# A change to a kernel

A Trainium2 kernel in Tile. Each change is traced through the code before it is run; then its result is given, and at the end why.

## The inputs

From the reference program:

~~~python
D_MODEL = 1024
BATCH = 1
SEQ = 256
DEPTH = 2
N_A_LAYERS = DEPTH // 2
N_B_LAYERS = DEPTH - N_A_LAYERS
CONV_WIDTH = 31
FOX_HEADS = 16
FOX_HEAD_DIM = D_MODEL // FOX_HEADS
MEM_LEN = 256
MEM_HEADS = 4
MEM_HEAD_DIM = D_MODEL // MEM_HEADS
D_FF = 4 * D_MODEL
Q_BLOCK = 128
RMS_EPS = 1e-6
LN_EPS = 1e-5
DEPTH_2 = 1
GLA_HEADS = 4
GLA_DK = D_MODEL // 16
GLA_DV = D_MODEL // 8
GLA_LOWRANK = 16
GLA_TAU = 16.0
GLA_CHUNK = 64
MOBA_HEADS = 4
MOBA_DH = 128
MOBA_BLOCK = 256
MOBA_TOPK = 3
MOBA_QCHUNK = 32
NUM_BUCKETS = 32
MAX_DISTANCE = 128
MAX_EXACT = NUM_BUCKETS // 2
D_FF_2 = 2816
FFN_RES = 0.5
EPS = 1e-6
N_MOD = 9
GLA_QK_W = GLA_HEADS * GLA_DK
GLA_V_W = GLA_HEADS * GLA_DV
MOBA_W = MOBA_HEADS * MOBA_DH
IN_SIZES = (GLA_QK_W, GLA_QK_W, GLA_V_W, GLA_LOWRANK, GLA_V_W, MOBA_W, MOBA_W, MOBA_W, D_MODEL, D_MODEL)
IN_WIDTH = sum(IN_SIZES)
_drawn_inputs = setup_inputs
def setup_inputs(seed=0):
    out = dict(first_inputs(seed))
    for name, value in second_inputs(seed + 1).items():
        if name != "x":
            out[name + "_2"] = value
    return out
def setup_inputs(seed=0):
    import zlib
    import numpy as np
    out = dict(_drawn_inputs(seed))
    spreads = {}
    factors = {'norm_mix_g': 2.958,
     'norm_mem_g': 8.0,
     'norm_memsrc_g': 8.0,
     'conv_pw1_b': 7.222,
     'conv_dw_b': 3.766,
     'conv_ln_g': 2.925,
     'conv_ln_b': 8.0,
     'kv_norm_g': 5.936,
     'b_ada_2': 6.522,
     'norm_ff1_2': 7.2,
     'norm_mix_2': 4.668,
     'b_gla_lr_2': 8.0,
     'gla_norm_2': 8.0,
     'rel_bias_2': 4.323,
     'norm_ff2_2': 7.532}
    for name, (base, spread) in spreads.items():
        noise = np.random.default_rng([zlib.crc32(name.encode()), seed]).standard_normal(out[name].shape)
        drawn = base * np.exp(spread * noise) if base else spread * noise
        out[name] = __import__('jax').numpy.asarray(drawn.astype(out[name].dtype))
    for name, factor in factors.items():
        out[name] = (out[name] * factor).astype(out[name].dtype)
    return out
~~~

## The kernel

This version passes the check below. Parts that the changes do not touch are left out, as marked.

~~~python
import math
from contextlib import ExitStack
import numpy as np
import concourse.bass as bass
import concourse.tile as tile
from concourse import mybir
F32 = mybir.dt.float32
F32R = mybir.dt.float32r
BF16 = mybir.dt.bfloat16
U8 = mybir.dt.uint8
AF = mybir.ActivationFunctionType
ALU = mybir.AluOpType
AX = mybir.AxisListType
PSUM = bass.MemoryType.PSUM
P = 128
S = 256
D = 1024
# ... lines 18 to 23 left out
ADA = 9
# ... lines 25 to 36 left out
def plan():
    L = []
    def ws(tag, w, l, cols):
# ... lines 40 to 195 left out
def consts():
    i = np.arange(P)
    ident = np.eye(P, dtype=np.float32)
# ... lines 199 to 230 left out
class Stream:
# ... lines 232 to 255 left out
    def _hs(self):
        kind, n = self.items[self.ph]
        if kind == "w":
            t = self.k.whp.tile([P, 2048], F32R, tag="wh", name="wh")
            self.k.nc.scalar.activation(t, self.raw[self.ph], AF.Copy)
            self.h[n] = t
        self.ph += 1
    def _ls(self):
        kind, n = self.items[self.pl]
        r = self.raw.pop(self.pl)
        if kind == "w":
            t = self.k.wlp.tile([P, 2048], F32R, tag="wl", name="wl")
            e = self.k.nc.gpsimd if self.pool_l[0] <= n < self.pool_l[1] else self.k.nc.vector
            e.tensor_tensor(t, r, self.h[n].bitcast(F32), op=ALU.subtract)
# ... lines 270 to 273 left out
    def pump(self, c, ha, la):
        def upto(x):
            return self.pos[min(x, self.n - 1)] + 1
        while self.ph < upto(c + ha):
            while self.pd <= self.ph:
                while self.pd >= self.pl + RAWB:
# ... lines 280 to 282 left out
        while self.pl < upto(c + la):
            self._ls()
        while self.pd < min(len(self.items), self.pl + RAWB):
            self._dma()
    def next(self, tag, ha=None, la=None):
        c = self.cur
        assert BIG[c][1] == tag, (BIG[c], tag)
# ... lines 290 to 296 stand in the diff
        self.stop, self.done = stop, False
    def vec(self, n, j=None):
        o, w = VEC[n]
        return self.vecs[:, o:o + w] if j is None else self.vecs[:, o + j:o + j + 1]
    def mm3(self, ps, terms):
        n = len(terms)
        for t, (lh, ll, rh, rl) in enumerate(terms):
            self.nc.tensor.matmul(ps, lh, rh, start=(t == 0), stop=False)
            self.nc.tensor.matmul(ps, lh, rl, start=False, stop=False)
            self.nc.tensor.matmul(ps, ll, rh, start=False, stop=(t == n - 1))
# ... lines 307 to 317 stand in the diff
                ps = self.psp.tile([P, 2, S], F32, tag="ps", name="ps")
                res.append(ps)
            self.mm3(ps[:, n % 2, :], [(wh[:, n, k], wl[:, n, k], h[:, k, :], l[:, k, :])
                                       for k in range(nk)])
        return res[0] if nt == 2 else res
    def new_acc(self):
        return [[self.accp.tile([P, 512], F32, tag="acc", name="acc") for _ in range(2)]
                for _ in range(2)]
    def as_mm(self, acc, T, half, wh, wl, j, h, l, first, last):
        nc = self.nc
        o = slice(half * 512, half * 512 + 512)
        ts = slice(T * P, T * P + P)
        nc.tensor.matmul(acc[T][half], h[:, ts], wh[:, j, o], start=first, stop=False)
        nc.tensor.matmul(acc[T][half], h[:, ts], wl[:, j, o], start=False, stop=False)
        nc.tensor.matmul(acc[T][half], l[:, ts], wh[:, j, o], start=False, stop=last)
    def as_full(self, acc, tag, hl2, first, last=False):
        wh, wl = self.S.next(tag)
        wh = wh.rearrange("p (j n) -> p j n", j=2)
        wl = wl.rearrange("p (j n) -> p j n", j=2)
        for j in range(2):
            for T in range(2):
# ... lines 339 to 362 stand in the diff
        g.tensor_tensor(out, out, self.mhalf[:, :n], op=ALU.pow)
# ... lines 364 to 395 stand in the diff
        return h, l
    def fpair(self):
        return (self.fp.tile([P, 2, S], F32R, tag="fh", name="fh"),
                self.fp.tile([P, 2, S], F32R, tag="fl", name="fl"))
    def split(self, hl, src):
        self.nc.scalar.activation(hl[0], src, AF.Copy)
        self.nc.vector.tensor_tensor(hl[1], src, hl[0].bitcast(F32), op=ALU.subtract)
    def kts(self, hl):
        h, l = hl
        return [(h[:, k, :], l[:, k, :]) for k in range(h.shape[1])]
    def ada_step(self, n, r):
        nc = self.nc
        v, q = divmod(n, 4)
        v = ADA_ORDER[v]
        if q == 0:
            self.ada_acc = self.adap.tile([P, D], F32, tag="acc_ada", name="acc_ada")
            nc.gpsimd.memset(self.ada_acc, 0.0)
            nc.sync.dma_start(self.ada_acc[0:1, :], self.i["b_ada"][:, v * D:(v + 1) * D])
        a = self.ada_acc
        for j in range(2):
            nc.vector.scalar_tensor_tensor(a, r[:, j * D:(j + 1) * D], self.cact[:, 2 * q + j:2 * q + j + 1], a,
                                           op0=ALU.mult, op1=ALU.add)
        if q == 3:
            self.ada_ready.append((v, a))
    def ada_finish(self):
        nc = self.nc
        while self.ada_ready:
            v, a = self.ada_ready.pop(0)
            if v % 3 == 2:
                g = a
                for half in range(2):
                    ps = self.psp.tile([P, 512], F32, tag="ps", name="psg")
                    nc.tensor.matmul(ps, self.ones, a[:, half * 512:half * 512 + 512], start=True, stop=True)
                    nc.scalar.activation(g[:, half * 512:half * 512 + 512], ps, AF.Copy,
                                         scale=1.0 if v == 5 else 0.5)
                self.gate[v // 3] = g
            else:
                ps = self.psp.tile([P, 8], F32, tag="ps", name="psc")
# ... lines 434 to 436 left out
                c = self.cols[:, v, :]
                if v % 3 == 0:
                    nc.vector.tensor_copy(c, ps)
                else:
                    nc.vector.scalar_tensor_tensor(c, ps, 1.0, self.vec(("n1", "nm", "n2")[v // 3]),
                                                   op0=ALU.add, op1=ALU.mult)
    def build(self):
        nc, tc = self.nc, self.tc
        with ExitStack() as ctx:
            E = ctx.enter_context
            self.cp = E(tc.tile_pool(name="cp", bufs=1))
            self.rawp = E(tc.tile_pool(name="rawp", bufs=RAWB))
            self.whp = E(tc.tile_pool(name="whp", bufs=WB))
            self.wlp = E(tc.tile_pool(name="wlp", bufs=WB))
            self.wk = E(tc.tile_pool(name="wk", bufs=2))
            self.t2 = E(tc.tile_pool(name="t2", bufs=5))
            self.setp = E(tc.tile_pool(name="setp", bufs=3))
            self.kvp = E(tc.tile_pool(name="kvp", bufs=4))
            self.accp = E(tc.tile_pool(name="accp", bufs=4, space=PSUM))
            self.psp = E(tc.tile_pool(name="psp", bufs=3, space=PSUM))
            dr = E(tc.tile_pool(name="dr", bufs=1, space=bass.MemoryType.DRAM))
            self.skew = [dr.tile([P, 384], F32, name=f"skew{h}") for h in range(4)]
            self.cvp = E(tc.tile_pool(name="cvp", bufs=1, space=PSUM))
# ... lines 460 to 463 left out
            n1 = [n for n, e in enumerate(BIG) if e[1] == ("mq", 0, 0)][0]
            nx = [n for n, e in enumerate(BIG) if e[1] == ("gu", 1, 0)][0]
            ny = [n for n, e in enumerate(BIG) if e[1] == (("dn", 1), 10)][0]
            nz = [n for n, e in enumerate(BIG) if e[1] == ("gq",)][0]
            at = [n1 + (nx - 4 - n1) * q // 28 for q in range(28)] + [nx + (ny - 4 - nx) * q // 4 for q in range(4)] \
                + [nz + 3 * q for q in range(4)]
# ... lines 470 to 475 stand in the diff
                self.conv(c0)
            self.adap = E(tc.tile_pool(name="adap", bufs=2))
            with ExitStack() as c1:
                self.block1(c1)
            if not self.done:
                self.block2()
            if self.stop:
                for T in range(2):
                    nc.sync.dma_start(self.out[T * P:(T + 1) * P, :], self.X[:, T, :])
    def at(self, name):
        if self.stop == name:
            self.done = True
        return self.done
    def start(self):
        nc, cp = self.nc, self.cp
        self.X = cp.tile([P, 2, D], F32, name="X")
        cst = cp.tile([P, 128 + 384 + 256 + 16], F32, name="cst")
        self.vecs = cp.tile([P, NVEC], F32, name="vecs")
        nc.sync.dma_start(self.X[:, 0, :], self.i["x"][0:P, :])
        nc.sync.dma_start(cst, self.i["cst"])
        nc.sync.dma_start(self.X[:, 1, :], self.i["x"][P:2 * P, :])
        nc.sync.dma_start(self.vecs, self.i["vec"])
        self.ident = cst[:, 0:128]
# ... lines 499 to 505 left out
        self.cols = cp.tile([P, ADA, 8], F32, name="cols")
        self.cact = cp.tile([P, 8], F32, name="cact")
        nc.scalar.activation(self.cact, self.vec("c"), AF.Silu)
    def block1(self, c1):
        nc, tc = self.nc, self.tc
        if self.at("conv"):
            return
        self.fp = c1.enter_context(tc.tile_pool(name="fp", bufs=3))
        self.att = c1.enter_context(tc.tile_pool(name="att", bufs=2))
        self.mem(0)
        if self.at("mem0"):
            return
        self.ff(0)
        if self.at("ff0"):
            return
        self.fox()
        if self.at("fox"):
            return
        self.mem(1)
        if self.at("mem1"):
# ... lines 526 to 529 left out
    def mem_chunk(self, l, which, i):
        nc = self.nc
        ps = self.ws(("mk" if which == "k" else "mv", l, i), self.memT[l])
        if (l, which) not in self.KV:
            self.KV[l, which] = self.kvp.tile([P, 8, S], F32, tag="kv", name="kv")
        kv = self.KV[l, which]
        if which == "k":
            nc.scalar.activation(kv[:, 2 * i:2 * i + 2, :], ps, AF.Copy)
        else:
            vt = self.t2.tile([P, 2, S], F32, tag="t2", name="vt")
            nc.scalar.activation(vt, ps, AF.Copy)
            pt = self.psp.tile([P, 2, S], F32, tag="ps", name="pt")
# ... lines 542 to 550 left out
    def conv(self, cc):
        nc, tc = self.nc, self.tc
        cvp = cc.enter_context(tc.tile_pool(name="conv", bufs=1))
# ... lines 554 to 556 left out
        mt = self.kvp.tile([P, 8, S], F32, tag="kv", name="mem")
# ... lines 558 to 566 left out
        xn = [self.wk.tile([P, D], F32, tag="xn", name="xn") for _ in range(2)]
        for T in range(2):
# ... lines 569 to 573 left out
        bp2 = self.wk.tile([P, D], F32, tag="xn", name="bp2")
# ... lines 575 to 604 left out
        self.S.pool_l = (3, 18)
        for i in range(8):
            ps = self.ws(("pw1", i), A)
            sg = self.t2.tile([P, S], F32, tag="t2", name="sg")
# ... lines 609 to 620 left out
        def ln_tr(upto):
            nonlocal trs
            while trs < upto:
                f = trs
                for T in range(2):
                    nc.tensor.transpose(lnp[T][f // 4][:, (f % 4) * P:(f % 4 + 1) * P],
                                        Y[:, f, T * P:(T + 1) * P], self.ident)
# ... lines 628 to 631 left out
        for q in range(8 + FILL["ln"]):
# ... lines 633 to 636 left out
            if lnp is None:
                lnp = self.new_acc()
# ... lines 639 to 643 left out
        r2 = cvp.tile([P, 2], F32, name="r2")
        yn = [self.wk.tile([P, D], F32, tag="xn", name="yn") for _ in range(2)]
        for T in range(2):
            nc.vector.bn_aggr(mv[:, T, :], bst[:, T])
            nc.gpsimd.tensor_scalar(r2[:, T:T + 1], mv[:, T, 1:2], LN_EPS, None, op0=ALU.add)
            nc.gpsimd.tensor_tensor(r2[:, T:T + 1], r2[:, T:T + 1], self.mhalf[:, 0:1], op=ALU.pow)
            for half in range(2):
                nc.vector.tensor_scalar(yn[T][:, half * 512:half * 512 + 512], lnp[T][half], mv[:, T, 0:1],
                                        r2[:, T:T + 1], op0=ALU.subtract, op1=ALU.mult)
        B = self.new_set()
        for b in range(4):
            pt = self.psp.tile([P, 2, S], F32, tag="ps", name="pt")
            for j in range(2):
                for T in range(2):
                    nc.tensor.transpose(pt[:, j, T * P:(T + 1) * P], yn[T][:, (2 * b + j) * P:(2 * b + j + 1) * P],
                                        self.ident)
            s = self.t2.tile([P, 2, S], F32, tag="t2", name="s")
            for j in range(2):
                k = 2 * b + j
                nc.scalar.activation(s[:, j, :], pt[:, j, :], AF.Silu, scale=self.vec("lng", k),
                                     bias=self.vec("lnb", k))
            nc.vector.tensor_copy(B[0][:, 2 * b:2 * b + 2, :], s)
            nc.vector.tensor_tensor(B[1][:, 2 * b:2 * b + 2, :], s, B[0][:, 2 * b:2 * b + 2, :].bitcast(F32),
                                    op=ALU.subtract)
        acc = self.new_acc()
        self.as_gemm(acc, "pw2", 4, self.kts(B), *self.resid_feed(acc, "mem0", "mem0"))
    def feed_pair(self, src, outs, bs=range(4)):
        nc = self.nc
        for b in bs:
            pt = self.psp.tile([P, 2, S], F32, tag="ps", name="pt")
            for j in range(2):
                for T in range(2):
                    nc.tensor.transpose(pt[:, j, T * P:(T + 1) * P], src[T][:, (2 * b + j) * P:(2 * b + j + 1) * P],
                                        self.ident)
            for (h, l), g in outs:
# ... lines 679 to 684 stand in the diff
        for c in range(n - 2):
            self.as_full(acc, (tag, c), kt[2 * c:2 * c + 2], c == 0)
        self.as_pair(acc, [(tag, n - 2), (tag, n - 1)], kt[2 * n - 4:], n == 2, done, feed)
    def resid_feed(self, acc, *gains):
        nc = self.nc
        ss = self.wk.tile([P, 2], F32, tag="ss", name="ss")
        self.rr = self.wk.tile([P, 2], F32, tag="rr", name="rr")
        rr = self.rr
        outs = []
        seen = {}
        for g in gains:
            if g not in seen:
                seen[g] = self.new_set()
                outs.append((seen[g], self.vec(g)))
        self.hl = [o[0] for o in outs]
# ... lines 700 to 708 stand in the diff
        return done, feed
    def mem(self, l):
        nc = self.nc
# ... lines 712 to 719 stand in the diff
            ps = self.ws(("mq", l, i), hl)
            qt = self.t2.tile([P, 2, S], F32, tag="t2", name="qt")
            nc.scalar.activation(qt, ps, AF.Copy)
            st["q", i] = qt
        def scores(i):
            ps = self.psp.tile([P, 2, S], F32, tag="ps", name="sps")
            qt = st.pop(("q", i))
# ... lines 727 to 731 left out
            nc.vector.reduce_max(m[:, 0:2], ps, axis=AX.X)
            nc.vector.tensor_tensor(m[:, 2:4], m[:, 0:2], sc[:, 2:4], op=ALU.mult)
            p = self.t2.tile([P, 2, S], F32, tag="t2", name="p")
            for T in range(2):
                nc.scalar.activation(p[:, T, :], ps[:, T, :], AF.Exp, scale=sc[:, T:T + 1],
                                     bias=m[:, 2 + T:3 + T], accum_out=m[:, 4 + T:5 + T])
            nc.vector.reciprocal(m[:, 6:8], m[:, 4:6])
            for T in range(2):
                nc.vector.tensor_scalar(p[:, T, :], p[:, T, :], m[:, 6 + T:7 + T], None, op0=ALU.mult)
            st["p", i] = p
        def av(i):
            p = st.pop(("p", i))
            pt = self.psp.tile([P, 2, S], F32, tag="ps", name="ptp")
            for t in range(2):
                for T in range(2):
                    nc.tensor.transpose(pt[:, t, T * P:(T + 1) * P], p[:, T, t * P:(t + 1) * P], self.ident)
            pT = self.t2.tile([P, 2, S], F32, tag="t2", name="pT")
            nc.scalar.activation(pT, pt, AF.Copy)
            ps = self.cvp.tile([P, 2, S], F32, tag="cv", name="ops")
            for d in range(2):
                for t in range(2):
                    nc.tensor.matmul(ps[:, d, :], V[:, 4 * t + i, d * P:(d + 1) * P], pT[:, t, :],
                                     start=(t == 0), stop=(t == 1))
            o = self.fpair()
# ... lines 756 to 761 stand in the diff
        scores(1)
        av(0)
        q(3)
        scores(2)
        av(1)
        acc = self.new_acc()
        self.as_full(acc, (("mo", l), 0), self.kts(st["o", 0]), True)
        scores(3)
        av(2)
        self.as_full(acc, (("mo", l), 1), self.kts(st["o", 1]), False)
        av(3)
        self.ada_finish()
        done, feed = self.resid_feed(acc, f"ff{l}")
        self.as_pair(acc, [(("mo", l), 2), (("mo", l), 3)], self.kts(st["o", 2]) + self.kts(st["o", 3]),
                     False, done, feed)
    def ff(self, l):
# ... lines 778 to 784 stand in the diff
        F = {}
        if l == 0:
            nxt = ("kvn", "mix1")
        else:
            nxt = None
            fg = self.wk.tile([P, D], F32, tag="xn", name="fg")
            nc.sync.dma_start(fg, self.i["fin1"].partition_broadcast(P))
# ... lines 792 to 797 stand in the diff
                F[i] = self.fpair()
                nc.scalar.activation(F[i][0], t, AF.Square)
                nc.vector.tensor_tensor(f, t, t, op=ALU.mult)
                nc.vector.tensor_tensor(F[i][1], f, F[i][0].bitcast(F32), op=ALU.subtract)
            j = i - FFLAG
            if j >= 0:
                if acc is None:
                    acc = self.new_acc()
                if j < 14:
                    self.as_full(acc, (("w2", l), j), self.kts(F.pop(j)), j == 0)
            if j % 2 == 0:
                self.ada_finish()
        if nxt is not None:
            _, feed = self.resid_feed(acc, *nxt)
        else:
            feed = None
        def done(T, half):
            o = slice(half * 512, half * 512 + 512)
            nc.vector.scalar_tensor_tensor(self.X[:, T, o], acc[T][half], r2[:, T:T + 1], self.X[:, T, o],
                                           op0=ALU.mult, op1=ALU.add)
            if l == 1 and half == 1:
                ss = self.wk.tile([P, 2], F32, tag="ss", name="ss")
                rr = self.wk.tile([P, 2], F32, tag="rr", name="rr")
                self.sumsq(T, ss)
                self.rstd(ss[:, T:T + 1], rr[:, T:T + 1], 1)
                nc.vector.scalar_tensor_tensor(self.X[:, T, :], self.X[:, T, :], rr[:, T:T + 1], fg,
                                               op0=ALU.mult, op1=ALU.mult)
                self.norm_x(T)
# ... lines 826 to 836 stand in the diff
        rr = self.wk.tile([P, 2], F32, tag="rr", name="rr")
        self.sumsq(T, ss)
        self.rstd(ss[:, T:T + 1], rr[:, T:T + 1], 1)
        self.xn[T] = self.wk.tile([P, D], F32, tag="xn", name="xn")
        nc.vector.tensor_scalar(self.xn[T], self.X[:, T, :], rr[:, T:T + 1], None, op0=ALU.mult)
    def small_w(self, dram):
        nc = self.nc
        h = self.wk.tile([P, 8, P], F32R, tag="xn", name="sh")
        l = self.wk.tile([P, 8, P], F32R, tag="xn", name="sl")
        for q in range(2):
            r = self.t2.tile([P, 4, P], F32, tag="t2", name="sr")
            nc.sync.dma_start(r.rearrange("p a b -> p (a b)"), dram[:, 512 * q:512 * q + 512])
            k = slice(4 * q, 4 * q + 4)
            nc.scalar.activation(h[:, k, :], r, AF.Copy)
            nc.vector.tensor_tensor(l[:, k, :], r, h[:, k, :].bitcast(F32), op=ALU.subtract)
        return h, l
    def small_ws(self, w, hl):
        ps = self.psp.tile([P, S], F32, tag="ps", name="pss")
        self.mm3(ps, [(w[0][:, k, :], w[1][:, k, :], hl[0][:, k, :], hl[1][:, k, :]) for k in range(8)])
        return ps
    def log_sigmoid(self, z, out):
        nc = self.nc
        sh = [P] + list(z.shape[1:])
        m = self.t2.tile(sh, F32, tag="t2", name="m")
        nc.vector.tensor_scalar(m, z, 0.0, None, op0=ALU.min)
        nc.vector.scalar_tensor_tensor(out, m, 2.0, z, op0=ALU.mult, op1=ALU.subtract)
        nc.scalar.activation(out, out, AF.Exp)
        nc.scalar.activation(out, out, AF.Ln, bias=1.0)
        nc.vector.tensor_tensor(out, m, out, op=ALU.subtract)
    def soft(self, sp, m):
        nc = self.nc
        nc.vector.tensor_scalar(m[:, 2:4], m[:, 0:2], -1.0, None, op0=ALU.mult)
        for T, sl in enumerate((slice(0, 128), slice(128, 384))):
            nc.scalar.activation(sp[:, sl], sp[:, sl], AF.Exp, bias=m[:, 2 + T:3 + T],
                                 accum_out=m[:, 4 + T:5 + T])
        nc.vector.reciprocal(m[:, 6:8], m[:, 4:6])
        for T, sl in enumerate((slice(0, 128), slice(128, 384))):
            nc.vector.tensor_scalar(sp[:, sl], sp[:, sl], m[:, 6 + T:7 + T], None, op0=ALU.mult)
    def fox(self):
        nc = self.nc
        hk, hq = self.hl
        rr = self.rr
        at = self.att
        fgw = self.small_w(self.i["fgw"])
        self.filler(FILL["fox"])
        scr = self.setp.tile([P, 2048], F32, tag="hs", name="scr")
# ... lines 883 to 888 stand in the diff
        ps = self.psp.tile([P, S], F32, tag="ps", name="psr")
        nc.tensor.matmul(ps, self.ones, dg.rearrange("p a b -> p (a b)"), start=True, stop=True)
# ... lines 891 to 900 stand in the diff
        self.as_pair(acc, [("fv", 2), ("fv", 3)], k8[4:8], False, done, None)
        ps = self.small_ws(fgw, hk)
        z = self.t2.tile([P, S], F32, tag="t2", name="z")
        nc.vector.tensor_tensor(z, ps, Rr[:, 0, :], op=ALU.mult)
        nc.vector.tensor_scalar(z, z, self.vec("fb"), None, op0=ALU.add)
        lf = self.t2.tile([P, S], F32, tag="t2", name="lf")
        self.log_sigmoid(z, lf)
        kq = self.kvp.tile([P, 8, S], F32, tag="kv", name="kq")
        def gemm(c, which):
            ps = self.ws(("f" + which, c), hk if which == "k" else hq)
            o = (c % 2) * 4 + (0 if which == "k" else 2)
            r = Rr[:, 0 if which == "k" else 1, :]
            nc.vector.tensor_tensor(kq[:, o:o + 2, :], ps, r[:, None, :].to_broadcast([P, 2, S]), op=ALU.mult)
        gemm(0, "k")
        pl = self.psp.tile([P, 2, P], F32, tag="ps", name="pl")
        for T in range(2):
            nc.tensor.transpose(pl[:, T, :], lf[:, T * P:(T + 1) * P], self.ident)
# ... lines 918 to 920 left out
        pc = self.psp.tile([P, S], F32, tag="ps", name="pc")
        nc.tensor.matmul(pc, lh[:, 0, :], trir, start=True, stop=False)
        nc.tensor.matmul(pc, ll[:, 0, :], trir, start=False, stop=True)
        nc.tensor.matmul(pc[:, P:], lh[:, 1, :], trir[:, :P], start=False, stop=False, skip_group_check=True)
        nc.tensor.matmul(pc[:, P:], ll[:, 1, :], trir[:, :P], start=False, stop=True, skip_group_check=True)
# ... lines 926 to 928 left out
        nc.scalar.activation(CL[0:32, :], ch[0:32, :].bitcast(F32), AF.Copy)
        nc.scalar.activation(CL[32:64, :], cl[32:64, :].bitcast(F32), AF.Copy)
        nc.scalar.activation(CL[64:128, :], one[64:128].to_broadcast([64, S]), AF.Copy)
        nc.scalar.activation(R[0:64, :], one[0:64].to_broadcast([64, S]), AF.Copy)
        nc.scalar.activation(R[64:96, :], ch[64:96, :].bitcast(F32), AF.Copy, scale=-1.0)
        nc.scalar.activation(R[96:128, :], cl[96:128, :].bitcast(F32), AF.Copy, scale=-1.0)
        st = {}
        def rh(h):
            if h < 16:
                t = scf[:, 7 if h % 2 else 1, :]
                nc.scalar.activation(t, R.bitcast(F32), AF.Copy, scale=self.delta[:, h:h + 1])
                st["r", h] = t
        def score(h):
            c, j = divmod(h, 4)
            o = (c % 2) * 4 + j // 2
            pp = slice(64 * (j % 2), 64 * (j % 2) + 64)
            ps = self.psp.tile([P, 384], F32, tag="ps", name="sps")
            r = st.pop(("r", h))
            for sl, q in ((slice(0, 128), slice(0, 128)), (slice(128, 384), slice(128, 256))):
# ... lines 948 to 958 left out
        def av(h):
            c, j = divmod(h, 4)
            sp = st.pop(("p", h))
            pt = self.psp.tile([P, 384], F32, tag="ps", name="ptp")
            for b in range(3):
                nc.tensor.transpose(pt[:, b * P:(b + 1) * P], sp[:, b * P:(b + 1) * P], self.ident)
            pT = self.t2.tile([P, 384], F32, tag="t2", name="pT")
# ... lines 966 to 972 left out
            nc.tensor.matmul(o[pp, j // 2, P:], V[:, 1, vs], pT[:, S:], start=False, stop=True,
                             skip_group_check=True)
# ... lines 975 to 986 left out
        for p, (c, w) in enumerate(((1, "k"), (1, "q"), (2, "k"), (2, "q"), (3, "k"), (3, "q"))):
# ... lines 988 to 990 left out
        acc = self.new_acc()
        self.as_full(acc, ("fo", 0), self.kts(st["f", 0]), True)
        pair(7)
        self.as_full(acc, ("fo", 1), self.kts(st["f", 1]), False)
        pair(8)
        self.ada_finish()
        done, feed = self.resid_feed(acc, "mem1")
        self.as_pair(acc, [("fo", 2), ("fo", 3)], self.kts(st["f", 2]) + self.kts(st["f", 3]), False, done, feed)
    def block2(self):
# ... lines 1000 to 1003 left out
        if self.at("sw1"):
# ... lines 1005 to 1008 left out
        if self.at("mix"):
# ... lines 1010 to 1013 left out
        self.at("sw2")
    def mod_feed(self, acc, v, gate):
        nc = self.nc
        hs = self.new_set()
        self.hl = [hs]
        self.xn = {}
        def done(T, half):
            o = slice(half * 512, half * 512 + 512)
            t = self.t2.tile([P, 512], F32, tag="t2", name="t")
            nc.vector.tensor_tensor(t, acc[T][half], gate[:, o], op=ALU.mult)
# ... lines 1024 to 1031 stand in the diff
        hl = self.hl[0]
        acc = None
        F = {}
        if t == 2:
            fin = self.wk.tile([P, D], F32, tag="xn", name="fin")
            nc.sync.dma_start(fin, self.i["fin2"].partition_broadcast(P))
        for i in range(22):
            ps = self.ws(("gu", t, i), hl)
            if i % 2 == 0:
                F[i // 2] = self.fpair()
            s = self.t2.tile([P, S], F32, tag="t2", name="s")
            nc.scalar.activation(s, ps[:, 0, :], AF.Silu)
            f = self.t2.tile([P, S], F32, tag="t2", name="f")
            nc.vector.tensor_tensor(f, s, ps[:, 1, :], op=ALU.mult)
# ... lines 1046 to 1048 left out
            if i % 2 == 1 and 0 <= j < 9:
                if acc is None:
                    acc = self.new_acc()
                self.as_full(acc, (("dn", t), j), self.kts(F.pop(j)), j == 0)
# ... lines 1053 to 1055 left out
        if t == 1:
            done, feed = self.mod_feed(acc, 3, self.gate[0])
        else:
            gate = self.gate[2]
            feed = None
            def done(T, half):
                o = slice(half * 512, half * 512 + 512)
                u = self.t2.tile([P, 512], F32, tag="t2", name="t")
                nc.vector.tensor_tensor(u, acc[T][half], gate[:, o], op=ALU.mult)
                nc.vector.tensor_tensor(self.X[:, T, o], u, self.X[:, T, o], op=ALU.add)
                if half == 1 and self.stop != "sw2":
                    ss = self.wk.tile([P, 2], F32, tag="ss", name="ss")
                    rr = self.wk.tile([P, 2], F32, tag="rr", name="rr")
                    self.sumsq(T, ss)
                    self.rstd(ss[:, T:T + 1], rr[:, T:T + 1], 1)
                    nc.vector.scalar_tensor_tensor(self.X[:, T, :], self.X[:, T, :], rr[:, T:T + 1], fin,
# ... lines 1072 to 1078 stand in the diff
        ku = self.kts(u)
        kv = [self.kvp.tile([P, 2048], F32, tag="kv", name=f"mixkv{j}") for j in range(4)]
        gvmv = kv[0].rearrange("p (t n) -> p t n", t=2)
        SG = kv[1][:, 0:1024].rearrange("p (t n) -> p t n", t=2)
        gq = kv[1][:, 1024:1536].rearrange("p (f n) -> p f n", f=2)
        gk = kv[1][:, 1536:2048].rearrange("p (f n) -> p f n", f=2)
        A = kv[2][:, 0:1536].rearrange("p (a h n) -> p a h n", a=3, h=4)
        mq = kv[3][:, 0:1024].rearrange("p (h n) -> p h n", h=4)
        mk = kv[3][:, 1024:2048].rearrange("p (h n) -> p h n", h=4)
# ... lines 1088 to 1090 left out
        e1 = self.setp.tile([P, 2048], F32, tag="hs", name="e1")
# ... lines 1092 to 1095 left out
        K7 = kv[2][:, 1536:1792].rearrange("p (f n) -> p f n", f=2)
# ... lines 1097 to 1100 left out
        lrw = kv[2][0:33, 1536:1792]
        aug = kv[2][0:33, 1792:2048]
        rel = mx.tile([32, 4], F32, name="rel")
        for q in range(2):
            t = self.t2.tile([P, 4, P], F32, tag="t2", name="t")
# ... lines 1106 to 1110 left out
        for q in range(3):
            t = self.t2.tile([P, 3, P], F32, tag="t2", name="t")
            nc.sync.dma_start(t.rearrange("p a b -> p (a b)"), self.i["dmask"][:, 384 * q:384 * q + 384])
            nc.scalar.activation(dm[:, 3 * q:3 * q + 3, :], t, AF.Copy)
        nc.gpsimd.memset(A[:, 0:2], 0.0)
        oh = self.t2.tile([32, 384], F32, tag="t2", name="oh")
        nc.sync.dma_start(oh, self.i["onehot"])
        for h in range(4):
            rl = self.t2.tile([32, P], F32, tag="t2", name="rl")
            nc.vector.tensor_copy(rl, rel[:, h:h + 1].to_broadcast([32, P]))
            ps = self.psp.tile([P, 384], F32, tag="ps", name="psb")
            nc.tensor.matmul(ps, rl, oh, start=True, stop=True)
            bt = self.t2.tile([P, 384], F32, tag="t2", name="bt")
            nc.scalar.activation(bt, ps, AF.Copy)
# ... lines 1125 to 1128 left out
            nc.gpsimd.tensor_tensor(BM[:, h, P:], BM[:, h, P:], self.cm[:, 0:P], op=ALU.add)
        acc = self.new_acc()
        self.as_pair(acc, [("vv", 0), ("vv", 1)], ku[0:4], True, None, None, final=False)
        def done(T, half):
            nc.scalar.activation(gvmv[:, T, half * 512:half * 512 + 512], acc[T][half], AF.Copy)
        self.as_pair(acc, [("vv", 2), ("vv", 3)], ku[4:8], False, done, None)
        glw = self.small_w(self.i["glw"])
        ps = self.ws(("gq",), u)
        nc.scalar.activation(gq, ps, AF.Copy, scale=0.125)
        ps = self.ws(("gk",), u)
        nc.scalar.activation(gk, ps, AF.Copy)
        ps = self.small_ws(glw, u)
        nc.gpsimd.memset(aug[32:33, :], 1.0)
        nc.scalar.activation(aug[0:32, :], ps[0:32, :], AF.Copy)
        zp = self.psp.tile([P, 2, S], F32, tag="ps", name="zp")
        for T in range(2):
            nc.tensor.matmul(zp[:, T, :], aug[:, T * P:(T + 1) * P], lrw, start=True, stop=True)
        z = self.t2.tile([P, 2, S], F32, tag="t2", name="z")
        nc.scalar.activation(z, zp, AF.Copy)
        la = self.t2.tile([P, 2, S], F32, tag="t2", name="la")
# ... lines 1149 to 1152 left out
        def decay(n):
            f, T = divmod(n, 2)
            fs = slice(f * P, f * P + P)
            E, Q = Et[n % 2], Qt[n % 2]
            for b in range(2):
                ps = self.psp.tile([P, 512], F32, tag="ps", name="psd")
# ... lines 1159 to 1167 left out
                nc.scalar.activation(E[:, 4 * b:4 * b + 4, :], ps.rearrange("p (a b) -> p a b", a=4), AF.Exp,
                                     scale=1.0 / 16)
            ts = slice(T * P, T * P + P)
# ... lines 1171 to 1174 left out
        def gla_scores(n):
            f, T = divmod(n, 2)
            Q = Qt[n % 2]
            ts = slice(T * P, T * P + P)
            for b in range(2):
                pss = [self.accp.tile([P, 4, P], F32, tag="acc", name="psg") for _ in range(2)]
                for v in range(4):
                    lv = 4 * b + v
                    for hh in range(2):
                        pp = slice(64 * hh, 64 * hh + 64)
                        kk, qq = (Kt[pp, lv, :], Q[pp, lv, :]) if lv < 7 else (gk[pp, f, ts], gq[pp, f, ts])
# ... lines 1186 to 1192 left out
                    ps = self.accp.tile([P, P], F32, tag="acc", name="psx")
# ... lines 1194 to 1197 left out
            ps = self.psp.tile([P, 4, P], F32, tag="ps", name="pso")
# ... lines 1199 to 1208 left out
            og = self.t2.tile([P, 4, P], F32, tag="t2", name="og")
# ... lines 1210 to 1213 left out
        def gla_tr(T):
            og = st.pop(("og", T))
            pt = self.psp.tile([P, 4, P], F32, tag="ps", name="pt")
            for h in range(4):
                nc.tensor.transpose(pt[:, h, :], og[:, h, :], self.ident)
            ts = slice(T * P, T * P + P)
            self.split((oa[0][:, :, ts], oa[1][:, :, ts]), pt)
        def mscore(h):
            ps = self.psp.tile([P, 384], F32, tag="ps", name="sps")
            sp = self.t2.tile([P, 384], F32, tag="t2", name="sp")
# ... lines 1224 to 1233 left out
        def mav(h):
            sp = st.pop(("p", h))
            pt = self.psp.tile([P, 384], F32, tag="ps", name="ptp")
            for b in range(3):
                nc.tensor.transpose(pt[:, b * P:(b + 1) * P], sp[:, b * P:(b + 1) * P], self.ident)
            pT = self.t2.tile([P, 384], F32, tag="t2", name="pT")
# ... lines 1240 to 1245 left out
            nc.tensor.matmul(o[:, h % 2, P:], gvmv[:, 1, vs], pT[:, S:], start=False, stop=True,
                             skip_group_check=True)
# ... lines 1248 to 1274 left out
        acc = [[self.accp.tile([P, 512], F32, tag="acc", name="acc")] for _ in range(2)]
        for c in range(2):
            wh, wl = self.S.next(("og", c))
            wh = wh.rearrange("p (j n) -> p j n", j=4)
            wl = wl.rearrange("p (j n) -> p j n", j=4)
            for j in range(4):
                for T in range(2):
                    h, l = ku[4 * c + j]
                    self.as_mm(acc, T, 0, wh, wl, j, h, l, c == 0 and j == 0, c == 1 and j == 3)
# ... lines 1284 to 1288 left out
        for T in range(2):
            nc.scalar.activation(SG[:, T, :], acc[T][0], AF.Silu)
            g3 = SG[:, T, :].rearrange("p (h n) -> p h n", h=4)
            nc.vector.tensor_tensor(g3, g3, gln[:, None, :].to_broadcast([P, 4, P]), op=ALU.mult)
        mav(3)
        mg = None
        for r in range(2):
            SA = self.wk.tile([P, 4, S], F32, tag="xn", name="SA")
            SB = self.wk.tile([P, 4, S], F32, tag="xn", name="SB")
# ... lines 1298 to 1308 left out
            if mg is None:
                mg = self.new_set()
            m1 = []
            for j, ps in enumerate(self.ws(("bra", r), oa, 4, 4)):
                m = self.t2.tile([P, 2, S], F32, tag="t2", name="m1")
                nc.vector.tensor_tensor(m, ps, SA[:, 2 * j:2 * j + 2, :], op=ALU.mult)
                m1.append(m)
            for j, ps in enumerate(self.ws(("brb", r), ob, 4, 4)):
                m = self.t2.tile([P, 2, S], F32, tag="t2", name="m2")
                nc.vector.tensor_tensor(m, ps, SB[:, 2 * j:2 * j + 2, :], op=ALU.mult)
                nc.vector.tensor_tensor(m, m, m1[j], op=ALU.add)
                k = slice(4 * r + 2 * j, 4 * r + 2 * j + 2)
                self.split((mg[0][:, k, :], mg[1][:, k, :]), m)
        acc = self.new_acc()
        km = self.kts(mg)
        self.as_full(acc, ("wo", 0), km[0:2], True)
# ... lines 1325 to 1331 stand in the diff
    cst, dm, lm, oh = consts()
    fgw = np.zeros((P, 8, P), np.float32)
    w = a["kvf_w"][:, 2048:2064].reshape(8, P, 16).transpose(1, 0, 2)
    for g in range(4):
        fgw[:, :, 32 * g:32 * g + 16] = w
    glw = np.zeros((P, 8, P), np.float32)
    glw[:, :, :16] = a["w_in_2"][0][:, GLR:GLR + 16].reshape(8, P, 16).transpose(1, 0, 2)
# ... lines 1339 to 1349 left out
def kernel(**inputs):
# ... lines 1351 to 1356 left out
    out = nc.dram_tensor("out", (S, D), F32, kind="ExternalOutput").ap()
# ... lines 1358 to 1360 left out
    return r.results[0]["out"].reshape(1, S, D)
~~~

## The check

Each version is built for the chip and then run in the instruction-level simulator with its race detector on. The run must end, and the outputs must be finite and agree with the reference within bounds. A version can fail by a data race, a semaphore race, a deadlock, NaN or inf, wrong values, a read of memory that it has not written, or a refusal by the build. The simulator fills memory that was never written with NaN and refuses most reads of bytes that still belong to an earlier tile. Tile gives a tile its slot at its first write; tiles of one tag take their slots in the order in which the code first writes them, while other ready work may be reordered; a deadlock over slots is found when the kernel is built.

## Change 1, to the kernel above

~~~diff
--- before.py
+++ after.py
@@ -290,7 +290,7 @@
         self.pump(c, HA if ha is None else ha, LA if la is None else la)
         self.cur += 1
         return self.h.pop(c), self.l.pop(c)
-HA, LA, RAWB, WB = 2, 1, 3, 3
+HA, LA, RAWB, WB = 2, 2, 3, 3
 class Kern:
     def __init__(self, tc, i, out, dbg=None, stop=None):
         self.tc, self.nc, self.i, self.out = tc, tc.nc, i, out
@@ -307,11 +307,27 @@
     def run_bg(self, n):
         for _ in range(min(n, len(self.bg))):
             self.bg.pop(0)()
+    def flush(self):
+        if self.pending is not None:
+            f, self.pending = self.pending, None
+            f()
     def ws(self, tag, hl, nt=2, nk=8):
+        nc = self.nc
         wh, wl = self.S.next(tag)
         wh = wh.rearrange("p (n k m) -> p n k m", n=nt, k=nk)
         wl = wl.rearrange("p (n k m) -> p n k m", n=nt, k=nk)
         h, l = hl
+        if self.pending is not None:
+            ps = self.psp.tile([P, 2, S], F32, tag="ps", name="ps")
+            for k in range(nk):
+                if k == nk // 2:
+                    self.flush()
+                for n in range(2):
+                    for q, (a, b) in enumerate(((wh, h), (wh, l), (wl, h))):
+                        nc.tensor.matmul(ps[:, n, :], a[:, n, k], b[:, k, :],
+                                         start=(k == 0 and n == 0 and q == 0), stop=(k == nk - 1 and q == 2),
+                                         skip_group_check=True)
+            return ps
         res = []
         for n in range(nt):
             if n % 2 == 0:
@@ -339,24 +355,37 @@
                 for half in range(2):
                     self.as_mm(acc, T, half, wh, wl, j, hl2[j][0], hl2[j][1],
                                first and j == 0, last and j == 1)
-    def as_pair(self, acc, tags, hl4, firsts, done, feed=None, final=True):
+    def as_pair(self, acc, tags, hl4, firsts, done, feed=None, final=True, whole=False):
         ws = []
         for n, t in enumerate(tags):
             wh, wl = self.S.next(t, *((1, 1) if n else ()))
             ws.append((wh.rearrange("p (j n) -> p j n", j=2), wl.rearrange("p (j n) -> p j n", j=2)))
-        for T in range(2):
-            for half in range(2):
-                for c in range(2):
-                    for j in range(2):
-                        h, l = hl4[2 * c + j]
-                        self.as_mm(acc, T, half, ws[c][0], ws[c][1], j, h, l,
-                                   firsts and c == 0 and j == 0, final and c == 1 and j == 1)
-                if T == 1 and half == 0 and feed is not None:
-                    feed(0)
-                if done is not None:
-                    done(T, half)
+        def group(T, half, at):
+            for n in range(4):
+                if n in at and feed is not None:
+                    for x in at[n]:
+                        feed(*x)
+                c, j = divmod(n, 2)
+                h, l = hl4[n]
+                self.as_mm(acc, T, half, ws[c][0], ws[c][1], j, h, l,
+                           firsts and n == 0, final and n == 3)
+            if done is not None:
+                done(T, half)
+        group(0, 0, {})
+        group(0, 1, {})
+        self.flush()
+        if whole:
+            group(1, 0, {})
+            group(1, 1, {2: [(0, 0), (0, 1)]})
+            last = [(1, 0), (1, 1)]
+        else:
+            group(1, 0, {2: [(0, 0)]})
+            group(1, 1, {1: [(0, 1)], 3: [(1, 0)]})
+            last = [(1, 1)]
         if feed is not None:
-            feed(1)
+            self.pending = lambda: [feed(*x) for x in last]
+            if whole:
+                self.flush()
     def rstd(self, ss, out, n=2, eps=RMS_EPS, dim=D):
         g = self.nc.gpsimd
         g.tensor_scalar(out, ss, 1.0 / dim, eps, op0=ALU.mult, op1=ALU.add)
@@ -364,32 +393,32 @@
     def sumsq(self, T, ss):
         j = self.wk.tile([P, D], BF16, tag="junk", name="junk", bufs=1)
         self.nc.scalar.activation(j, self.X[:, T, :], AF.Square, accum_out=ss[:, T:T + 1])
-    def feed(self, T, src, outs, mod=None):
+    def feed(self, T, b, src, outs, mod=None):
         nc = self.nc
         ts = slice(T * P, T * P + P)
-        for b in range(2):
-            pt = self.psp.tile([P, 4, P], F32, tag="ps", name="pt")
-            for j in range(4):
-                k = 4 * b + j
-                nc.tensor.transpose(pt[:, j, :], src[:, k * P:(k + 1) * P], self.ident)
+        ks = range(4 * b, 4 * b + 4)
+        pt = self.psp.tile([P, 4, P], F32, tag="ps", name="pt")
+        for j, k in enumerate(ks):
+            nc.tensor.transpose(pt[:, j, :], src[:, k * P:(k + 1) * P], self.ident)
+        if mod is None:
             for (h, l), g in outs:
-                for j in range(4):
-                    k = 4 * b + j
-                    if mod is None:
-                        nc.scalar.activation(h[:, k, ts], pt[:, j, :], AF.Copy, scale=g[:, k:k + 1])
-                        nc.vector.scalar_tensor_tensor(l[:, k, ts], pt[:, j, :], g[:, k:k + 1],
-                                                       h[:, k, ts].bitcast(F32),
-                                                       op0=ALU.mult, op1=ALU.subtract)
-                if mod is not None:
-                    u = self.t2.tile([P, 4, P], F32, tag="t2", name="u")
-                    for j in range(4):
-                        k = 4 * b + j
-                        nc.scalar.activation(h[:, k, ts], pt[:, j, :], AF.Identity,
-                                             scale=g[:, k:k + 1], bias=mod[:, k:k + 1])
-                        nc.vector.tensor_scalar(u[:, j, :], pt[:, j, :], g[:, k:k + 1], mod[:, k:k + 1],
-                                                op0=ALU.mult, op1=ALU.add)
-                    kk = slice(4 * b, 4 * b + 4)
-                    nc.vector.tensor_tensor(l[:, kk, ts], u, h[:, kk, ts].bitcast(F32), op=ALU.subtract)
+                for j, k in enumerate(ks):
+                    nc.scalar.activation(h[:, k, ts], pt[:, j, :], AF.Copy, scale=g[:, k:k + 1])
+            for (h, l), g in outs:
+                for j, k in enumerate(ks):
+                    nc.vector.scalar_tensor_tensor(l[:, k, ts], pt[:, j, :], g[:, k:k + 1],
+                                                   h[:, k, ts].bitcast(F32), op0=ALU.mult, op1=ALU.subtract)
+            return
+        (h, l), g = outs[0]
+        u = self.t2.tile([P, 4, P], F32, tag="t2", name="u")
+        for j, k in enumerate(ks):
+            nc.scalar.activation(h[:, k, ts], pt[:, j, :], AF.Identity, scale=g[:, k:k + 1],
+                                 bias=mod[:, k:k + 1])
+        for j, k in enumerate(ks):
+            nc.vector.tensor_scalar(u[:, j, :], pt[:, j, :], g[:, k:k + 1], mod[:, k:k + 1],
+                                    op0=ALU.mult, op1=ALU.add)
+        kk = slice(4 * b, 4 * b + 4)
+        nc.vector.tensor_tensor(l[:, kk, ts], u, h[:, kk, ts].bitcast(F32), op=ALU.subtract)
     def new_set(self):
         h = self.setp.tile([P, KT, S], F32R, tag="hs", name="hs")
         l = self.setp.tile([P, KT, S], F32R, tag="ls", name="ls")
@@ -470,6 +499,7 @@
             self.S.set_order(len(BIG), at)
             self.bg = []
             self.ada_ready = []
+            self.pending = None
             self.gate = {}
             self.start()
             with ExitStack() as c0:
@@ -679,6 +709,8 @@
                 for j in range(2):
                     k = 2 * b + j
                     nc.scalar.activation(h[:, k, :], pt[:, j, :], AF.Copy, scale=g[:, k:k + 1])
+                for j in range(2):
+                    k = 2 * b + j
                     nc.vector.scalar_tensor_tensor(l[:, k, :], pt[:, j, :], g[:, k:k + 1],
                                                    h[:, k, :].bitcast(F32), op0=ALU.mult, op1=ALU.subtract)
     def as_gemm(self, acc, tag, n, kt, done, feed):
@@ -700,9 +732,9 @@
         def done(T, half):
             o = slice(half * 512, half * 512 + 512)
             nc.vector.tensor_tensor(self.X[:, T, o], acc[T][half], self.X[:, T, o], op=ALU.add)
-        def feed(T):
-            self.feed(T, self.X[:, T, :], outs)
-            if T == 1:
+        def feed(T, b):
+            self.feed(T, b, self.X[:, T, :], outs)
+            if (T, b) == (1, 1):
                 for t in range(2):
                     self.sumsq(t, ss)
                 self.rstd(ss, rr)
@@ -712,8 +744,6 @@
         hl, rr = self.hl[0], self.rr
         self.filler(FILL[f"mem{l}"])
         sc = self.wk.tile([P, 4], F32, tag="sc", name="sc")
-        nc.gpsimd.tensor_scalar(sc[:, 0:2], rr, 1.0 / 16, None, op0=ALU.mult)
-        nc.gpsimd.tensor_scalar(sc[:, 2:4], rr, -1.0 / 16, None, op0=ALU.mult)
         K, V = self.KV[l, "k"], self.KV[l, "v"]
         st = {}
         def q(i):
@@ -756,6 +786,8 @@
             self.split(o, ps)
             st["o", i] = o
         q(0)
+        nc.gpsimd.tensor_scalar(sc[:, 0:2], rr, 1.0 / 16, None, op0=ALU.mult)
+        nc.gpsimd.tensor_scalar(sc[:, 2:4], rr, -1.0 / 16, None, op0=ALU.mult)
         q(1)
         scores(0)
         q(2)
@@ -778,7 +810,7 @@
         nc = self.nc
         hl = self.hl[0]
         r2 = self.wk.tile([P, 2], F32, tag="r2", name="r2")
-        nc.gpsimd.tensor_tensor(r2, self.rr, self.rr, op=ALU.mult)
+        rr = self.rr
         if l == 0:
             self.filler(FILL["ff0"])
         acc = None
@@ -792,6 +824,8 @@
         for i in range(16 + FFLAG):
             if i < 16:
                 ps = self.ws(("w1", l, i), hl)
+                if i == 0:
+                    nc.gpsimd.tensor_tensor(r2, rr, rr, op=ALU.mult)
                 t = self.t2.tile([P, 2, S], F32, tag="t2", name="t")
                 nc.scalar.activation(t, ps, AF.Relu)
                 f = self.t2.tile([P, 2, S], F32, tag="t2", name="f")
@@ -826,11 +860,11 @@
         if l == 1:
             hs = self.new_set()
             self.hl = [hs]
-            def feed(T):
-                self.feed(T, self.xn[T], [(hs, self.cols[:, 1, :])], self.cols[:, 0, :])
+            def feed(T, b):
+                self.feed(T, b, self.xn[T], [(hs, self.cols[:, 1, :])], self.cols[:, 0, :])
             self.xn = {}
         F4 = self.kts(F.pop(14)) + self.kts(F.pop(15))
-        self.as_pair(acc, [(("w2", l), 14), (("w2", l), 15)], F4, False, done, feed)
+        self.as_pair(acc, [(("w2", l), 14), (("w2", l), 15)], F4, False, done, feed, whole=(l == 1))
     def norm_x(self, T):
         nc = self.nc
         ss = self.wk.tile([P, 2], F32, tag="ss", name="ss")
@@ -883,6 +917,10 @@
         scf = self.setp.tile([P, 8, S], F32R, tag="ls", name="scf")
         trir = scf[:, 0, :]
         nc.scalar.activation(trir, self.tri, AF.Copy)
+        V = self.kvp.tile([P, 2, D], F32, tag="kv", name="foxv")
+        acc = self.new_acc()
+        k8 = self.kts(hk)
+        self.as_pair(acc, [("fv", 0), ("fv", 1)], k8[0:4], True, None, None, final=False)
         dg = self.t2.tile([P, 2, P], F32, tag="t2", name="dg")
         for T in range(2):
             nc.vector.tensor_scalar(dg[:, T, :], self.ident, rr[:, T:T + 1], None, op0=ALU.mult)
@@ -891,10 +929,6 @@
         Rr = scr[:, 1536:2048].rearrange("p (a b) -> p a b", a=2)
         nc.scalar.activation(Rr[:, 0, :], ps, AF.Copy)
         nc.scalar.activation(Rr[:, 1, :], ps, AF.Copy, scale=0.125)
-        V = self.kvp.tile([P, 2, D], F32, tag="kv", name="foxv")
-        acc = self.new_acc()
-        k8 = self.kts(hk)
-        self.as_pair(acc, [("fv", 0), ("fv", 1)], k8[0:4], True, None, None, final=False)
         def done(T, half):
             nc.scalar.activation(V[:, T, half * 512:half * 512 + 512], acc[T][half], AF.Copy,
                                  scale=rr[:, T:T + 1])
@@ -1024,8 +1058,8 @@
             nc.vector.tensor_tensor(self.X[:, T, o], t, self.X[:, T, o], op=ALU.add)
             if half == 1:
                 self.norm_x(T)
-        def feed(T):
-            self.feed(T, self.xn[T], [(hs, self.cols[:, v + 1, :])], self.cols[:, v, :])
+        def feed(T, b):
+            self.feed(T, b, self.xn[T], [(hs, self.cols[:, v + 1, :])], self.cols[:, v, :])
         return done, feed
     def swiglu(self, t):
         nc = self.nc
@@ -1072,7 +1106,7 @@
                                                    op0=ALU.mult, op1=ALU.mult)
                     nc.sync.dma_start(self.out[T * P:(T + 1) * P, :], self.X[:, T, :])
         self.as_pair(acc, [(("dn", t), 9), (("dn", t), 10)], self.kts(F.pop(9)) + self.kts(F.pop(10)),
-                     False, done, feed)
+                     False, done, feed, whole=True)
     def mixing(self):
         nc, mx = self.nc, self.mx
         u = self.hl[0]
@@ -1325,7 +1359,7 @@
         self.as_full(acc, ("wo", 1), km[2:4], False)
         self.ada_finish()
         done, feed = self.mod_feed(acc, 6, self.gate[1])
-        self.as_pair(acc, [("wo", 2), ("wo", 3)], km[4:8], False, done, feed)
+        self.as_pair(acc, [("wo", 2), ("wo", 3)], km[4:8], False, done, feed, whole=True)
 TAPS = 15
 def host_arrays(inputs):
     a = {k: np.asarray(v) for k, v in inputs.items()}
~~~

### Trace

1. Hunks in order.
- `LA` goes from 1 to 2. This touches the `wl`, raw and ada timing.
- `flush` is new, and `ws` gains a branch that interleaves n inside k in one `ps` bank.
- `as_pair` is recut into `group`, with feeds placed mid-group and the last feeds parked in `self.pending`.
- `feed` is split by b, with h loops before l loops.
- `self.pending = None` is set in `build`.
- `feed_pair` has its loop split.
- The `resid_feed` feed takes (T, b).
- In `mem`, the `sc` writes move after `q(0)`.
- In `ff`, `r2` is written after the first `ws`, and `whole=(l == 1)` is passed.
- In `fox`, the first `fv` pair moves before `dg`.
- `mod_feed` takes (T, b), and `swiglu` and `mixing` pass `whole=True`.

2. `LA = 2` with `WB = 3`: can the `wl` slots run out? At `next` for c, `pump` makes `wl` through c+2. Live tiles are c, c+1 and c+2, which is three. The slot for c+2 comes from c-1, whose matmuls are already written in the code. In `as_pair`, the first `next` for c0 makes c0+2. The second uses `(1, 1)` at c0+1, which reaches c0+2 again, so nothing is added. The next consumer, c0+2, asks for c0+3 and c0+4 after every matmul of c0 and c0+1 has been issued. `wh` already ran at this distance. Three slots suffice.

3. Does the earlier subtract block a queue? `e.tensor_tensor(t, r, self.h[n]...)` for c+2 waits on c-1's matmuls. Later VectorE work (`done`, the flushed l writes) may sit behind it. Those c-1 matmuls precede c on TensorE and do not need that later work, so no cycle forms. Raw slots are released by `_ls`, which now comes sooner, so `self.pd < min(len(self.items), self.pl + RAWB)` still bounds three raws.

4. Ada steps ride on the same stream, so they move one weight earlier. Can `adap` with `bufs=2` be oversubscribed? Steps are spaced about (nx-4-n1)/28, roughly 3.3 entries if fillers are ignored (96 entries from `mq` 0 to `gu` 1 give 92/28). A vector's last step and the first step of the vector two later are about 16 entries apart.
- The longest stretch without `ada_finish` runs from j=14 of `ff(0)` to after `fo` 1.
- With that count, vector starts are 0, 13, 26, 39, 52, 65 and ends are 9, 23, 36, 49, 62. At c=37 the pump reaches 39, and 36 is finished at j=12. At `fo` 1 (c=53) it reaches 55: vectors 3 and 4 are live, and 65 is not reached.
- Near nx, the eighth vector starts at c=nx-2. The seventh ended around nx-8 and is finished by j=14.
- The ninth starts at c=nz-2, inside `vv`, after gate 0's last read in `swiglu(1)`.

`FILL` and `ADA_ORDER` are left out, so this is supported rather than exact.

5. The `ws` branch: do the accumulation bits come out right? `ps` is [P, 2, 256] fp32, or 2048 bytes, exactly one bank. `start` is true only for k=0, n=0, q=0. The Trainium skill's PSUM page says `first_mm` clears the whole bank's bits on the written quadrants, and that a later matmul without it overwrites where the bit is clear.
- First trip: n=0 q=0 clears and writes columns 0..255. n=0 q=1 and q=2 add. n=1 q=0 finds clear bits on 256..511 and overwrites; its q=1 and q=2 add.
- k=3 adds throughout.
- k=7 q=2 stops both halves.

The transposes inserted at k=4 go to `pt`, another live tile and therefore another bank. No second start touches `ps`. The start matmul reads the same `wh` and `h` tiles as its neighbours, so it is ready no later than the n=1 one. The TensorE page has matmuls start and complete in program order.

6. Is anything read before the parked feed writes it? In the non-whole case the feeds run (0,0) in group (1,0), then (0,1) and (1,0) in group (1,1), with (1,1) parked. k=0..3 needs b=0 for both T: (0,0) and (1,0) are done. At `if k == nk // 2` the flush writes k=4..7 for T=1, before the matmul with k=4 is written. nk is 8 and nt is 2 in every `ws` that can meet a pending feed: `mk`/`mv`, `mq`, `w1`. `bra` and `brb` with nt=4 come after `whole=True`, which flushes at once.

7. Are the feed sources ready? feed(1,0) runs at n=3 of group (1,1), before `done(1,1)`. It transposes X columns 0..511 of T=1, which `done(1, 0)` wrote. feed(0,1) reads columns 512..1023 of T=0, after `done(0,1)`. The (1,1) feed waits until after `done(1,1)`. For the normed cases, `xn[0]` exists after `done(0,1)`, and both T=0 feeds sit in group (1,1). `last` for T=1 runs after `done(1,1)` creates `xn[1]`. Late binding of `feed` and `last` stays inside one call's closure.

8. `rr` is written only in feed (1,1). Who reads it early?
- In `mem`, `sc` is now after `q(0)`, whose `ws` flushes.
- In `ff`, `r2` follows `ws` at i=0, and the local `rr = self.rr` is taken before `resid_feed` rebinds it.
- In `fox`, `dg` reads `rr` after the first `as_pair`. That call flushes after groups (0,0) and (0,1), which use only `k8[0:4]`.

The second pair, `k8[4:8]`, comes after the flush. If a filler's `mem_chunk` meets the pending feed first, its `ws` flushes earlier, which is harmless.

9. Slots around the flush. In `psp`, `ps` and one `pt` are live, against three. In `fox`, `trir` takes the third `ls` slot after the feed's first writes of the two sets, so the order of first writes stays. `acc` there reuses banks whose `done` reads are already written. `fg`, `xn[0]` and `xn[1]` share two `xn` slots: `fg` is last read in `done(1,1)` just before `norm_x(1)` writes, so a slot frees.

10. `feed` and `feed_pair` with the loops split: the l write reads `h` after the same-index h write, and operands and engines are unchanged. ScalarE and VectorE both read `pt`. The Trainium skill's PSUM page makes a same-bank overlap an error, and the generated dependencies serialize two engines within one tensor. `u` takes one of five `t2` slots. `pending` is set before `start` and `conv`, so the first `ws` finds the name.

11. Scope: the feed parked at the end of `conv` outlives `c0`. It uses `X`, `vecs`, `wk`, `setp` and `psp`, all opened outside `c0`. The last `as_pair` has `feed` None, so nothing stays parked at the end.

12. Weighing. No certain fault was found. What remains is ada slot phase under the unseen `FILL` (deadlock). The riskiest new access is the k=4..7 read of `h` in the pending branch, closed by `self.flush()` at `k == nk // 2`. The forecast is that the version should pass.

Verdict before the run: it passes the check (chance of passing: 83 in 100).

### Result

The version passed the check.

## Why change 1 passed

A near version read memory that it had not written, or went out of bounds:

~~~text
RuntimeError: Attempt to read data for sbuf tensor rr_2392 (id: 193) accessed memory that's uninitialized
~~~

From that version to this one:

~~~diff
--- before.py
+++ after.py
@@ -745,6 +745,4 @@
         self.filler(FILL[f"mem{l}"])
         sc = self.wk.tile([P, 4], F32, tag="sc", name="sc")
-        nc.gpsimd.tensor_scalar(sc[:, 0:2], rr, 1.0 / 16, None, op0=ALU.mult)
-        nc.gpsimd.tensor_scalar(sc[:, 2:4], rr, -1.0 / 16, None, op0=ALU.mult)
         K, V = self.KV[l, "k"], self.KV[l, "v"]
         st = {}
@@ -789,4 +787,6 @@
             st["o", i] = o
         q(0)
+        nc.gpsimd.tensor_scalar(sc[:, 0:2], rr, 1.0 / 16, None, op0=ALU.mult)
+        nc.gpsimd.tensor_scalar(sc[:, 2:4], rr, -1.0 / 16, None, op0=ALU.mult)
         q(1)
         scores(0)
@@ -811,5 +811,5 @@
         hl = self.hl[0]
         r2 = self.wk.tile([P, 2], F32, tag="r2", name="r2")
-        nc.gpsimd.tensor_tensor(r2, self.rr, self.rr, op=ALU.mult)
+        rr = self.rr
         if l == 0:
             self.filler(FILL["ff0"])
@@ -825,4 +825,6 @@
             if i < 16:
                 ps = self.ws(("w1", l, i), hl)
+                if i == 0:
+                    nc.gpsimd.tensor_tensor(r2, rr, rr, op=ALU.mult)
                 t = self.t2.tile([P, 2, S], F32, tag="t2", name="t")
                 nc.scalar.activation(t, ps, AF.Relu)
@@ -916,4 +918,8 @@
         trir = scf[:, 0, :]
         nc.scalar.activation(trir, self.tri, AF.Copy)
+        V = self.kvp.tile([P, 2, D], F32, tag="kv", name="foxv")
+        acc = self.new_acc()
+        k8 = self.kts(hk)
+        self.as_pair(acc, [("fv", 0), ("fv", 1)], k8[0:4], True, None, None, final=False)
         dg = self.t2.tile([P, 2, P], F32, tag="t2", name="dg")
         for T in range(2):
@@ -924,8 +930,4 @@
         nc.scalar.activation(Rr[:, 0, :], ps, AF.Copy)
         nc.scalar.activation(Rr[:, 1, :], ps, AF.Copy, scale=0.125)
-        V = self.kvp.tile([P, 2, D], F32, tag="kv", name="foxv")
-        acc = self.new_acc()
-        k8 = self.kts(hk)
-        self.as_pair(acc, [("fv", 0), ("fv", 1)], k8[0:4], True, None, None, final=False)
         def done(T, half):
             nc.scalar.activation(V[:, T, half * 512:half * 512 + 512], acc[T][half], AF.Copy,
~~~

The riskiest place is `rr`. Only `self.rstd(ss, rr)` writes it, under `if (T, b) == (1, 1):`, and `as_pair` now parks that feed in `self.pending` when `whole` is false. A reader written before a `flush` therefore reads a tile with no earlier write. The deciding rule is the check's: a read must follow a write. Tile orders dependent accesses as the code writes them and cannot invent a producer that comes later.

The near version kept the old readers. In `ff`, `nc.gpsimd.tensor_tensor(r2, self.rr, self.rr, op=ALU.mult)` stood before any `ws`, so it certainly preceded the flush. The `sc` lines in `mem` and `dg` in `fox` stood before it too, unless a filler ran a `ws` first. The message names an uninitialized `rr_2392` but no instruction; the repair moves only these readers and the run then passes, so it is one of them, though the message does not say which. In the kernel before the change, `feed(1)` ran inside `as_pair`, which protected the same lines.

The passing version puts `sc` after `q(0)`, whose `ws` flushes at `if k == nk // 2:`. It puts `r2` after the first `w1` `ws`, and `dg` after the `fv` pair, whose `as_pair` flushes after `group(0, 1, {})`, unless a filler ran a `ws` first. That pair needs only `k8[0:4]`, already fed. The `ff` line `rr = self.rr` also binds the old tile before `resid_feed` rebinds the name.

The trace in hindsight. The forecast was right. Step 8 decided it: it asked who reads `rr` before feed (1,1) and closed `mem`, `ff` and `fox` each with the `ws` or `as_pair` that flushes. Step 6 closed the companion risk, k=4..7 of `h`. The ada positions recount, if fillers are ignored: 92/28 is about 3.3, with starts 0, 13, 26, 39, 52, 65 and ends 9, 23, 36, 49, 62. Step 4 rested on the left-out `FILL` and `ADA_ORDER`; the pass settles that no slot deadlock arises in this build. Step 2's three `wl` slots are settled likewise. PSUM timing on the chip was not run.

To carry over. When a change parks the tail of a producer in a deferred call, list every tile that tail writes, including small statistics such as `rr`, and check that each reader of the part it writes is written after the call that flushes it.
